# Attention probabilities staged through a DMA for single-pass fp32r transposes, with a new interleaving of attention steps

A Trainium2 kernel in Tile, reviewed for correctness before it was run.

## The reference

~~~python
import jax, jax.numpy as jnp
from jax import lax
import numpy as np
D_MODEL = 1024
BATCH = 1
SEQ = 256
DEPTH = 2
N_A_LAYERS = DEPTH // 2
N_B_LAYERS = DEPTH - N_A_LAYERS
D_FF = 2816
D_RNN = 1344
N_LRU_BLOCKS = 16
LRU_BLOCK = D_RNN // N_LRU_BLOCKS
CONV_WIDTH = 4
LRU_C = 8.0
N_HEADS = 16
HEAD_DIM = 64
D_ATTN = N_HEADS * HEAD_DIM
Q_BLOCK = 128
EPS = 1e-6
kernel_name = "yoco_rglru_forgetting_attention_macaron"
def rms_norm(x, g):
    xf = x.astype(jnp.float32)
    y = xf * lax.rsqrt(jnp.mean(xf * xf, axis=-1, keepdims=True) + EPS)
    return (y * g.astype(jnp.float32)).astype(x.dtype)
def swiglu(x, w_gate, w_up, w_down):
    return (jax.nn.silu(x @ w_gate) * (x @ w_up)) @ w_down
def causal_depthwise_conv(x, w, b):
    S = x.shape[1]
    xp = jnp.pad(x, ((0, 0), (CONV_WIDTH - 1, 0), (0, 0)))
    y = b
    for k in range(CONV_WIDTH):
        y = y + xp[:, k:k + S] * w[k]
    return y
def rg_lru(x, w_a, b_a, w_x, b_x, lam):
    Bn, S, _ = x.shape
    xb = x.reshape(Bn, S, N_LRU_BLOCKS, LRU_BLOCK)
    r = jax.nn.sigmoid(jnp.einsum('bsnc,ncd->bsnd', xb, w_a).reshape(Bn, S, D_RNN) + b_a)
    i = jax.nn.sigmoid(jnp.einsum('bsnc,ncd->bsnd', xb, w_x).reshape(Bn, S, D_RNN) + b_x)
    log_a = -LRU_C * r.astype(jnp.float32) * jax.nn.softplus(-lam.astype(jnp.float32))
    a = jnp.exp(log_a)
    u = jnp.sqrt(-jnp.expm1(2.0 * log_a)) * (i * x).astype(jnp.float32)
    def combine(c1, c2):
        a1, b1 = c1
        a2, b2 = c2
        return a1 * a2, a2 * b1 + b2
    _, h = lax.associative_scan(combine, (a, u), axis=1)
    return h.astype(x.dtype)
def recurrent_block(x, w_in, conv_w, conv_b, w_a, b_a, w_x, b_x, lam, w_out):
    gx = x @ w_in
    gate, rec = gx[..., :D_RNN], gx[..., D_RNN:]
    rec = causal_depthwise_conv(rec, conv_w, conv_b)
    rec = rg_lru(rec, w_a, b_a, w_x, b_x, lam)
    return (jax.nn.gelu(gate) * rec) @ w_out
def shared_kv(h, g, w_kv, w_f, b_f):
    Bn, S, _ = h.shape
    hn = rms_norm(h, g)
    kv = (hn @ w_kv).reshape(Bn, S, 2, N_HEADS, HEAD_DIM)
    k = kv[:, :, 0].transpose(0, 2, 1, 3)
    v = kv[:, :, 1].transpose(0, 2, 1, 3)
    log_f = jax.nn.log_sigmoid((hn @ w_f + b_f).astype(jnp.float32))
    c = jnp.cumsum(log_f, axis=1).transpose(0, 2, 1)
    return k, v, c
def forgetting_attention(xq, w_q, w_o, k, v, c):
    Bn, S, _ = xq.shape
    q = (xq @ w_q).reshape(Bn, S, N_HEADS, HEAD_DIM).transpose(0, 2, 1, 3) * (HEAD_DIM ** -0.5)
    outs = []
    for blk in range(S // Q_BLOCK):
        q0 = blk * Q_BLOCK
        end = q0 + Q_BLOCK
        logits = jnp.einsum('bhqd,bhkd->bhqk', q[:, :, q0:end], k[:, :, :end]).astype(jnp.float32)
        logits = logits + c[:, :, q0:end, None] - c[:, :, None, :end]
        qpos = q0 + jnp.arange(Q_BLOCK)
        kpos = jnp.arange(end)
        logits = jnp.where(kpos[None, :] <= qpos[:, None], logits, -jnp.inf)
        p = jax.nn.softmax(logits, axis=-1).astype(v.dtype)
        outs.append(jnp.einsum('bhqk,bhkd->bhqd', p, v[:, :, :end]))
    o = jnp.concatenate(outs, axis=2).transpose(0, 2, 1, 3).reshape(Bn, S, D_ATTN)
    return o @ w_o
def setup_inputs(seed: int = 0) -> dict:
    key = jax.random.key(seed)
    ks = iter(jax.random.split(key, 40))
    f32 = jnp.float32
    def nrm(shape, fan_in):
        return jax.random.normal(next(ks), shape, f32) * (fan_in ** -0.5)
    def gain(shape):
        return 1.0 + 0.05 * jax.random.normal(next(ks), shape, f32)
    def small(shape):
        return 0.02 * jax.random.normal(next(ks), shape, f32)
    L, NA, NB = DEPTH, N_A_LAYERS, N_B_LAYERS
    x = jax.random.normal(next(ks), (BATCH, SEQ, D_MODEL), f32)
    u = jax.random.uniform(next(ks), (NA, D_RNN), f32, minval=0.9, maxval=0.999)
    a0 = u ** (1.0 / LRU_C)
    rg_lambda = jnp.log(a0) - jnp.log1p(-a0)
    return {
        "x": x,
        "ffn1_pre_g": gain((L, D_MODEL)),
        "ffn1_w_gate": nrm((L, D_MODEL, D_FF), D_MODEL),
        "ffn1_w_up": nrm((L, D_MODEL, D_FF), D_MODEL),
        "ffn1_w_down": nrm((L, D_FF, D_MODEL), D_FF),
        "ffn1_post_g": gain((L, D_MODEL)),
        "mix_pre_g": gain((L, D_MODEL)),
        "mix_post_g": gain((L, D_MODEL)),
        "ffn2_pre_g": gain((L, D_MODEL)),
        "ffn2_w_gate": nrm((L, D_MODEL, D_FF), D_MODEL),
        "ffn2_w_up": nrm((L, D_MODEL, D_FF), D_MODEL),
        "ffn2_w_down": nrm((L, D_FF, D_MODEL), D_FF),
        "ffn2_post_g": gain((L, D_MODEL)),
        "rg_w_in": nrm((NA, D_MODEL, 2 * D_RNN), D_MODEL),
        "rg_conv_w": nrm((NA, CONV_WIDTH, D_RNN), CONV_WIDTH),
        "rg_conv_b": small((NA, D_RNN)),
        "rg_w_a": nrm((NA, N_LRU_BLOCKS, LRU_BLOCK, LRU_BLOCK), LRU_BLOCK),
        "rg_b_a": small((NA, D_RNN)),
        "rg_w_x": nrm((NA, N_LRU_BLOCKS, LRU_BLOCK, LRU_BLOCK), LRU_BLOCK),
        "rg_b_x": small((NA, D_RNN)),
        "rg_lambda": rg_lambda,
        "rg_w_out": nrm((NA, D_RNN, D_MODEL), D_RNN),
        "kv_norm_g": gain((D_MODEL,)),
        "w_kv": nrm((D_MODEL, 2 * D_ATTN), D_MODEL),
        "w_fgate": nrm((D_MODEL, N_HEADS), D_MODEL),
        "b_fgate": jax.random.uniform(next(ks), (N_HEADS,), f32, minval=1.0, maxval=4.0),
        "attn_w_q": nrm((NB, D_MODEL, D_ATTN), D_MODEL),
        "attn_w_o": nrm((NB, D_ATTN, D_MODEL), D_ATTN),
    }
def reference(x, ffn1_pre_g, ffn1_w_gate, ffn1_w_up, ffn1_w_down, ffn1_post_g,
              mix_pre_g, mix_post_g,
              ffn2_pre_g, ffn2_w_gate, ffn2_w_up, ffn2_w_down, ffn2_post_g,
              rg_w_in, rg_conv_w, rg_conv_b, rg_w_a, rg_b_a, rg_w_x, rg_b_x, rg_lambda, rg_w_out,
              kv_norm_g, w_kv, w_fgate, b_fgate, attn_w_q, attn_w_o):
    h = x
    k = v = c = None
    for layer in range(DEPTH):
        if layer == N_A_LAYERS:
            k, v, c = shared_kv(h, kv_norm_g, w_kv, w_fgate, b_fgate)
        f = swiglu(rms_norm(h, ffn1_pre_g[layer]), ffn1_w_gate[layer], ffn1_w_up[layer], ffn1_w_down[layer])
        h = h + 0.5 * rms_norm(f, ffn1_post_g[layer])
        hn = rms_norm(h, mix_pre_g[layer])
        if layer < N_A_LAYERS:
            j = layer
            m = recurrent_block(hn, rg_w_in[j], rg_conv_w[j], rg_conv_b[j], rg_w_a[j], rg_b_a[j],
                                rg_w_x[j], rg_b_x[j], rg_lambda[j], rg_w_out[j])
        else:
            j = layer - N_A_LAYERS
            m = forgetting_attention(hn, attn_w_q[j], attn_w_o[j], k, v, c)
        h = h + rms_norm(m, mix_post_g[layer])
        f = swiglu(rms_norm(h, ffn2_pre_g[layer]), ffn2_w_gate[layer], ffn2_w_up[layer], ffn2_w_down[layer])
        h = h + 0.5 * rms_norm(f, ffn2_post_g[layer])
    return h
_drawn_inputs = setup_inputs
def setup_inputs(seed=0):
    import zlib
    import numpy as np
    out = dict(_drawn_inputs(seed))
    spreads = {}
    factors = {'rg_b_a': 8.0, 'rg_b_x': 8.0}
    for name, (base, spread) in spreads.items():
        noise = np.random.default_rng([zlib.crc32(name.encode()), seed]).standard_normal(out[name].shape)
        drawn = base * np.exp(spread * noise) if base else spread * noise
        out[name] = __import__('jax').numpy.asarray(drawn.astype(out[name].dtype))
    for name, factor in factors.items():
        out[name] = (out[name] * factor).astype(out[name].dtype)
    return out
~~~

## The kernel before

This version passed the check below.

Parts that the change does not touch are left out, as marked.

~~~python
import math
from contextlib import ExitStack
import concourse.bass as bass
import concourse.tile as tile
from concourse import mybir
from concourse.masks import make_identity
from concourse._compat import with_exitstack
F32 = mybir.dt.float32
F32R = mybir.dt.float32r
BF16 = mybir.dt.bfloat16
AF = mybir.ActivationFunctionType
ALU = mybir.AluOpType
AX = mybir.AxisListType
P = 128
D = 1024
S = 256
DFF = 2816
DRNN = 1344
BLK = 84
RT = 126
NRT = 11
NH = 16
HD = 64
EPS = 1e-6
RAW = 5
WB = 9
HT = 5
LAG = 7
MID = 4
NEG = -1e30
LOAD = 1.9
LATE = 4.0
SHARE = 0.8
# ... lines 34 to 36 left out
def trunk_kernel(ctx: ExitStack, tc: tile.TileContext, A: dict, out: bass.AP):
# ... lines 38 to 40 left out
    cpool = ctx.enter_context(tc.tile_pool(name="const", bufs=1))
    wpool = ctx.enter_context(tc.tile_pool(name="w", bufs=1))
    hpool = ctx.enter_context(tc.tile_pool(name="h", bufs=1))
    spool = ctx.enter_context(tc.tile_pool(name="small", bufs=4))
    psum = ctx.enter_context(tc.tile_pool(name="psum", bufs=1, space=bass.MemoryType.PSUM))
    dram = ctx.enter_context(tc.tile_pool(name="dram", bufs=1, space=bass.MemoryType.DRAM))
# ... lines 47 to 50 left out
    def mmbank():
        return psum.tile([P, 512], F32, tag="mm", name=nm("mm"), bufs=4)
    def gtbank():
        return psum.tile([P, 512], F32, tag="gt", name=nm("gt"), bufs=2)
    def trbank():
        return psum.tile([P, 512], F32, tag="tr", name=nm("tr"), bufs=2)
# ... lines 57 to 82 left out
    h = [hpool.tile([P, D], F32, tag=f"h{t}", name=f"h{t}") for t in range(2)]
    def load_h(t, a, b, q=nc.sync):
        q.dma_start(h[t][:, a * P:b * P], A["x"][0, t * P:(t + 1) * P, a * P:b * P])
    grow0 = spool.tile([P, 512], F32, tag="junk", name="grow0", bufs=1)[:16, :P]
    nc.scalar.dma_start(grow0, A["ffn1_pre_g"].rearrange("l (k p) -> (l k) p", p=P))
    ident = cpool.tile([P, P], F32, name="ident")
    make_identity(nc, ident)
    identr = cpool.tile([P, P], F32R, name="identr")
    nc.vector.tensor_copy(identr, ident)
    mhalf = cpool.tile([P, 1], F32, name="mhalf")
    nc.gpsimd.memset(mhalf, -0.5)
    warm = cpool.tile([P, 1], F32, name="warm")
    nc.scalar.activation(warm, mhalf, AF.Silu)
    def keep_busy(n):
        ps = trbank()
        for _ in range(n):
            nc.tensor.matmul(ps, nc.const_aps.tensor(1.0, (P, P), BF16), nc.const_aps.tensor(1.0, (P, 512), BF16),
                             start=True, stop=True)
    gT = cpool.tile([P, 56], F32, name="gT")
    def gains_T(rows, n, c):
        tp = trbank()
        nc.tensor.transpose(tp[:, :n], rows, ident[:n, :n])
        nc.vector.tensor_scalar(gT[:, c:c + n], tp[:, :n], 32.0, None, ALU.mult)
    GI = {("ffn1", 0): 0, ("ffn1", 1): 8, ("mix", 0): 16, ("mix", 1): 24,
          ("ffn2", 0): 32, ("ffn2", 1): 40, "kv": 48}
    xhi = hpool.tile([P, 8, S], F32R, name="xhi")
    xlo = hpool.tile([P, 8, S], F32R, name="xlo")
# ... lines 110 to 115 left out
    def new_raw():
        return wpool.tile([P, 1024], F32, tag="raw", name=nm("raw"), bufs=RAW)
# ... lines 118 to 127 left out
    def split(rawv, parts, n, pieces=1, pin=False):
        u = Unit()
        hi = wpool.tile([P, 1024], F32R, tag="whi", name=nm("whi"), bufs=WB)
        lo = wpool.tile([P, 1024], F32R, tag="wlo", name=nm("wlo"), bufs=WB)
# ... lines 132 to 140 left out
    def mm3(ps, xh, xl, wh, wl, first, last):
        tensor_work(3 * wh.shape[1])
        nc.tensor.matmul(ps, xh, wh, start=first, stop=False)
        nc.tensor.matmul(ps, xh, wl, start=False, stop=False)
        nc.tensor.matmul(ps, xl, wh, start=False, stop=last)
    def mm3w(ps, wh, wl, xh, xl, first, last):
        tensor_work(3 * xh.shape[1])
        nc.tensor.matmul(ps, wh, xh, start=first, stop=False)
        nc.tensor.matmul(ps, wh, xl, start=False, stop=False)
        nc.tensor.matmul(ps, wl, xh, start=False, stop=last)
    def rstd_of(ss, n, f=1.0, add=nc.gpsimd):
        v = spool.tile([P, 1], F32, tag="nv", name=nm("nv"))
        add.tensor_scalar(v, ss[:, 0:1], ss[:, 1:2] if n == 2 else 0.0, D * EPS * f * f, ALU.add, ALU.add)
        r = spool.tile([P, 1], F32, tag="rstd", name=nm("rstd"), bufs=8)
        nc.gpsimd.tensor_tensor(r, v, mhalf, ALU.pow)
        return r
    def square_sum(src, acc, f=1.0):
        junk = spool.tile([P, D], BF16, tag="junk", name=nm("junk"), bufs=1)
        nc.scalar.activation(junk[:, :src.shape[1]], src, AF.Square, scale=f, accum_out=acc)
    def new_ss():
        return spool.tile([P, 2], F32, tag="ss", name=nm("ss"))
    def to_tp(src, n):
        tp = gtbank()
        for j in range(4):
            nc.tensor.transpose(tp[:, j * P:(j + 1) * P], src[:, n * 512 + j * P:n * 512 + (j + 1) * P], ident)
        return tp
    def x_upper(tp, dest, n):
        gi, xh, xl = dest
        xg = hpool.tile([P, 4, P], F32, tag="t1", name=nm("xg"), bufs=2)
        g = gT[:, gi + 4 * n:gi + 4 * n + 4].unsqueeze(2).to_broadcast([P, 4, P])
        nc.vector.tensor_tensor(xg, tp.rearrange("p (a b) -> p a b", a=4), g, ALU.mult)
        nc.scalar.activation(xh[:, 4 * n:4 * n + 4, :], xg, AF.Copy)
        return xg
# ... lines 174 to 198 left out
    def enter(t, dests, pf, gb, half, last=False, normed=False, wait=3):
        f = 1.0 / 16 if half else 1.0 / 32
        ss = new_ss()
        t1 = []
        urgent = tc.high_priority()
        urgent.__enter__()
        for n in range(2):
            square_sum(pf[n], ss[:, n:n + 1], f)
        for n in range(2):
            if n == 1 and last:
                r = rstd_of(ss, 2, f, nc.vector)
            t1.append(hpool.tile([P, 512], F32, tag="t1", name=nm("t1"), bufs=2))
            nc.vector.tensor_tensor(t1[n], pf[n], gb[:, n * 512:(n + 1) * 512], ALU.mult)
        if not last:
            r = rstd_of(ss, 2, f)
# ... lines 214 to 218 left out
        for c, m, q in pieces:
            hn = h[t][:, c:c + m]
            for a in range(c, c + m, 512):
                n = min(m, 512)
                nc.vector.scalar_tensor_tensor(h[t][:, a:a + n], t1[a // 512][:, a % 512:a % 512 + n], r[:, 0:1],
                                               h[t][:, a:a + n], ALU.mult, ALU.add)
            if last:
# ... lines 226 to 237 left out
        def normed_x():
# ... lines 239 to 243 left out
            for n in range(2):
                hn.append(hpool.tile([P, 512], F32, tag="t1", name=nm("hn"), bufs=2))
                nc.vector.tensor_scalar(hn[n], h[t][:, n * 512:(n + 1) * 512], rs[t][:, 0:1], None, ALU.mult)
            def go():
                tps = []
                for n in range(2):
                    tp = gtbank()
                    for j in range(4):
                        nc.tensor.transpose(tp[:, j * P:(j + 1) * P], hn[n][:, j * P:(j + 1) * P], ident)
                    tps.append(tp)
                to_x_tiles(tps, dests[0])
            defer(6, go)
# ... lines 256 to 260 left out
    def gain_bcast(src):
        gb = hpool.tile([P, D], F32, tag="gb", name=nm("gb"), bufs=1)
# ... lines 263 to 268 left out
    OPEN = 4
# ... lines 270 to 386 left out
    def ffn_items(pool_of, wg, wu, wd, post_g, next_dests, last=False, normed=False):
        hid = {}
        sil = {}
        box = {}
        def hid_tiles(t):
            if t not in hid:
                hid[t] = (pool_of().tile([P, 22, P], F32R, tag=f"hhi{t}", name=nm("hhi"), bufs=1),
                          pool_of().tile([P, 22, P], F32R, tag=f"hlo{t}", name=nm("hlo"), bufs=1))
            return hid[t]
        def post_gate(c0, nn):
            def f(t, ps):
                s = pool_of().tile([P, 512], F32, tag="sil", name=nm("sil"), bufs=2)
# ... lines 399 to 401 left out
        def post_up(c0, nn):
            alone = nn < 512
            made = []
            def f(t, ps):
                hh, hl = hid_tiles(t)
                s = sil[t][:, :nn]
                pr = pool_of().tile([P, 512], F32, tag="prod", name=nm("prod"), bufs=2)
                nc.vector.scalar_tensor_tensor(pr[:, :nn], ps, rs[t][:, 0:1], s, ALU.mult, ALU.mult)
                if alone:
                    moved = pool_of().tile([P, 512], F32R, tag="sil", name=nm("prr"), bufs=2)
                else:
                    moved = hpool.tile([P, 512], F32R, tag="t1", name=nm("prr"), bufs=2)
                nc.sync.dma_start(moved[:, :nn].bitcast(F32), pr[:, :nn])
                made.append((moved, hh, hl))
                if alone or t == 1:
                    todo = list(made)
                    made.clear()
                    defer(HT, lambda: [hidden_T(*m) for m in todo])
            def hidden_T(moved, hh, hl):
                tp = trbank()
                for j in range(nn // P):
                    nc.tensor.transpose(tp[:, j * P:(j + 1) * P].bitcast(F32R), moved[:, j * P:(j + 1) * P], identr)
                k0 = c0 // P
                hv = hh[:, k0:k0 + nn // P, :].rearrange("p a b -> p (a b)")
                lv = hl[:, k0:k0 + nn // P, :].rearrange("p a b -> p (a b)")
                nc.scalar.activation(hv, tp[:, :nn], AF.Copy)
                nc.vector.tensor_tensor(lv, tp[:, :nn], hv.bitcast(F32), ALU.subtract)
            return f
        i0 = len(items)
# ... lines 431 to 438 left out
        def load_gb():
            box["gb"] = gain_bcast(post_g)
        ahead(i0 + 24, load_gb)
        def post_down(t, accs):
            enter(t, next_dests(t), accs, box["gb"], True, last, normed)
        row_items(wd, [P] * 22, lambda t, k: (hid[t][0][:, k, :], hid[t][1][:, k, :]), post_down, 4 if last else 2)
        return i0
# ... lines 446 to 448 left out
    def open_pool(key, name):
        cm = tc.tile_pool(name=name, bufs=1, reuse_waits="tile")
        pools[key] = cm.__enter__()
        return cm
    def other_gains():
        grow = spool.tile([P, 512], F32, tag="junk", name="grow", bufs=1)[:40, :P]
        for i, name in enumerate(("mix_pre_g", "ffn2_pre_g")):
            nc.gpsimd.dma_start(grow[16 * i:16 * i + 16, :], A[name].rearrange("l (k p) -> (l k) p", p=P))
        nc.gpsimd.dma_start(grow[32:40, :], A["kv_norm_g"].rearrange("(k p) -> k p", p=P))
        defer(5, lambda: gains_T(grow, 40, 16))
    def log1p_into(dst, e, pool, shape, tag):
        d = pool.tile(shape, F32, name=nm(tag))
        s = pool.tile(shape, F32, name=nm(tag))
        q = pool.tile(shape, F32, name=nm(tag))
        w = pool.tile(shape, F32, name=nm(tag))
# ... lines 464 to 472 left out
    rw_cm = tc.tile_pool(name="rgw", bufs=1)
    rw = rw_cm.__enter__()
    NP = 8 * NRT
    prow = rw.tile([NP, RT], F32, name="prow")
    par = rw.tile([RT, NP], F32, name="par")
    hb = rw.tile([RT, 2 * NRT], F32, name="hb")
    la = rw.tile([RT, NRT], F32, name="la")
    ex = rw.tile([RT, NRT], F32, name="ex")
    sp = rw.tile([RT, NRT], F32, name="sp")
    sp2 = rw.tile([RT, NRT], F32, name="sp2")
    sp4 = rw.tile([RT, NRT], F32, name="sp4")
    def rg_params_load():
        nc.gpsimd.memset(prow, 0.0)
        rows = [A["rg_conv_w"][0, i] for i in range(4)] + [A[n][0] for n in ("rg_conv_b", "rg_b_a", "rg_b_x", "rg_lambda")]
        for i, r in enumerate(rows):
            nc.gpsimd.dma_start(prow[i * NRT:i * NRT + 10, :], r[:10 * RT].rearrange("(t p) -> t p", p=RT))
            nc.gpsimd.dma_start(prow[i * NRT + 10:i * NRT + 11, :BLK], r[10 * RT:].rearrange("(t p) -> t p", p=BLK))
    def rg_params():
        tp = trbank()
        nc.tensor.transpose(tp[:RT, :NP], prow, ident[:NP, :NP])
        nc.vector.tensor_copy(par, tp[:RT, :NP])
        nc.vector.tensor_scalar(hb, par[:, 5 * NRT:7 * NRT], 0.5, None, ALU.mult)
        lam = par[:, 7 * NRT:8 * NRT]
# ... lines 496 to 509 left out
    GCOLS = [(0, 512), (512, 512), (1024, DRNN - 1024)]
# ... lines 511 to 517 left out
    def add_gate_unit(g, k0, kn):
# ... lines 519 to 521 left out
        def work(t, u):
# ... lines 523 to 528 left out
            if k0 + kn == 8:
                if t not in toks:
                    toks[t] = pools["r"].tile([P, DRNN], F32, name=f"tok{t}")
# ... lines 532 to 569 left out
    def conv(p, ps):
# ... lines 571 to 573 left out
        xc = pools["r"].tile([RT, 2, S], F32, tag="xc", name=nm("xc"), bufs=4)
# ... lines 575 to 586 left out
    def gw_unit(p):
        tl, w = tiles_of(p), pw(p)
        m = len(tl)
        n = m * RT if m == 2 else BLK
        box = {}
        def prep():
            v = box["w"] = rw.tile([P, 1024], F32, tag="gy", name=nm("gw"), bufs=6)[:w, :2 * m * n]
            nc.gpsimd.memset(v, 0.0)
            for g, name in enumerate(("rg_w_a", "rg_w_x")):
                src = A[name][0]
# ... lines 597 to 604 left out
        def work():
            wv, xc = box["w"], xcs[p]
            flush(("c", p))
            if p >= 3:
                flush(("y", (p - 3) // 2))
            ps = [gtbank() for _ in range(m)]
            def gate(g, j, k, rows, start, stop):
                o = g * m * n + k * n + j * RT
                nc.tensor.matmul(ps[j][:w, g * S:(g + 1) * S], wv[rows, o:o + w], xc[rows, k, :], start=start, stop=stop,
                                 skip_group_check=True)
            for g in range(2):
# ... lines 616 to 622 left out
            th[p] = [pools["r"].tile([RT, 2, S], F32, tag=f"th{g}", name=nm("th"), bufs=3) for g in range(2)]
# ... lines 624 to 631 left out
    def after_gates(p):
        tl, w = tiles_of(p), pw(p)
        m = len(tl)
        z, b, xc = th[p][0][:w, :m, :], th[p][1][:w, :m, :], xcs[p][:w, :m, :]
        box = {}
        def zz():
            if p % 2 == 0:
                tt[p // 2] = pools["r"].tile([RT, 4, S], F32, tag="tt", name=nm("tt"), bufs=3)
            t_ = box["t"] = tt[p // 2][:, 2 * (p % 2):2 * (p % 2) + 2, :]
            for (dst, f, c) in ((t_, AF.Tanh, sp2), (th[p][0], AF.Exp, sp4)):
                for j, i in enumerate(tl):
                    nc.scalar.activation(dst[:w, j, :], th[p][0][:w, j, :], f, bias=c[:w, i:i + 1], scale=c[:w, i:i + 1])
            nc.vector.scalar_tensor_tensor(xc, b, 1.0, xc, ALU.add, ALU.mult)
        def newton():
            nc.vector.tensor_scalar(z, z, 0.5, 0.5, ALU.mult, ALU.add)
            nc.vector.scalar_tensor_tensor(b, box["t"][:w, :m, :], 1.0, z, ALU.add, ALU.mult)
        def newton2():
            nc.vector.scalar_tensor_tensor(b, b, 2.0, z, ALU.subtract, ALU.mult)
# ... lines 650 to 654 left out
    def batch(g):
# ... lines 656 to 673 left out
        def gate_T(t):
            tok = toks[t][:, 4 * g * RT:]
            tp = tps[t] = trbank()
            for j in range(len(pairs) * 2 if g < 2 else 3):
                w = width(4 * g + j)
                nc.tensor.transpose(tp[:w, j * P:(j + 1) * P], tok[:, j * RT:j * RT + w], ident)
        def product(t):
            y = ys[t] = pools["r"].tile([RT, 4, P], F32, tag="y", name=nm("y"), bufs=2)
            if t == 0:
                yy[g] = [rw.tile([P, 1024], F32R, tag="gy", name=nm("y"), bufs=6).rearrange("p (t a b) -> p t a b", t=2, a=4)
                         for _ in range(2)]
            for (a, b, w) in parts_of(g):
                tp = tps[t][:w, a * P:b * P].rearrange("p (a b) -> p a b", a=b - a)
                nc.vector.tensor_tensor(y[:w, a:b, :], tp, tt[g][:w, a:b, t * P:(t + 1) * P], ALU.mult)
                nc.scalar.activation(yy[g][0][:w, t, a:b, :], y[:w, a:b, :], AF.Copy)
        def low(t):
# ... lines 690 to 718 left out
    RG_ORDER = ("0g0 0g1 0g2 0g3 0g4 0g5 0g6 0g7 1g0 1g1 r0 1g2 r1 gw0 1g3 1g4 r2 gw1 1g5 1g6 r3 gw2 1g7 "
                "0g8 0g9 0g10 r4 gw3 r5 1g8 gw4 1g9 1g10 gw5").split()
    OUT_ORDER = [0] * 8 + [1] * 6 + [0] * 3 + [1] * 5
# ... lines 722 to 736 left out
    def dests_l1(t):
        zx[t] = (pools["f"].tile([P, 22, P], F32R, tag=f"hhi{t}", name=nm("zhi"), bufs=1),
                 pools["f"].tile([P, 22, P], F32R, tag=f"hlo{t}", name=nm("zlo"), bufs=1))
# ... lines 740 to 742 left out
    def kv_tiles():
        lp = ctx.enter_context(tc.tile_pool(name="kv", bufs=1, reuse_waits="tile"))
        kv["kT"] = lp.tile([P, NH // 2, S], F32, name="kT")
        kv["v"] = [lp.tile([P, D], F32, name=f"v{t}") for t in range(2)]
        kv["lf"] = [lp.tile([P, NH + 8], F32, name=f"lf{t}")[:, :NH] for t in range(2)]
        kv["cq"] = [lp.tile([P, NH], F32, name=f"cq{t}") for t in range(2)]
        kv["bfb"] = lp.tile([P, NH], F32, name="bfb")
        kv["triu"] = lp.tile([P, P], F32, name="triu")
        kv["one"] = lp.tile([P, 32], F32, name="one")[:, :1]
        kv["bias0"] = lp.tile([P, NH, P], F32, name="bias0")
        kv["rows"] = dram.tile([NH, S], F32, name="crows")
        kv["bias1"] = dram.tile([P, NH, S], F32, name="bias1d")
    def kv_constants():
        keep = tc.keep_in_program_order
        triu = kv["triu"]
        keep(nc.gpsimd.dma_start(kv["bfb"], A["b_fgate"].partition_broadcast(P)))
        keep(nc.gpsimd.memset(triu, 1.0))
        keep(nc.gpsimd.affine_select(out=triu, in_=triu, compare_op=ALU.is_ge, fill=0.0, base=0,
                                     pattern=[[1, P]], channel_multiplier=-1))
        keep(nc.gpsimd.memset(kv["one"], 1.0))
    def only_earlier(v):
        tc.keep_in_program_order(
            nc.gpsimd.affine_select(out=v, in_=v, compare_op=ALU.is_ge, fill=NEG, base=0,
                                    pattern=[[0, 4], [-1, P]], channel_multiplier=1))
    def key_rows(v, h0, nh, k):
        tc.keep_in_program_order(nc.gpsimd.dma_start(v, kv["rows"][h0:h0 + nh, k * P:(k + 1) * P].partition_broadcast(P)))
    parts_of_bias = {}
    def bias_rows(i):
        def f():
            if i == 0:
                key_rows(kv["bias1"][:, :, :P], 0, NH, 0)
            v = parts_of_bias[i] = pools["f"].tile([P, 512], F32, tag="sil", name=nm("bp"), bufs=2).rearrange(
# ... lines 775 to 777 left out
    def bias_part(i):
        def f():
            v = parts_of_bias.pop(i)
            only_earlier(v)
            tc.keep_in_program_order(nc.gpsimd.dma_start(kv["bias1"][:, 4 * i:4 * i + 4, P:], v))
        return f
    def att_rows():
        tc.keep_in_program_order(nc.scalar.activation(warm, mhalf, AF.Exp))
        tc.keep_in_program_order(nc.gpsimd.dma_start(att["bias1"], kv["bias1"]))
    def heads_T(pool, ps, t, n, scale, dst, tag, bufs):
        tok = pool.tile([P, 512], F32, tag=tag, name=nm("htok"), bufs=bufs)
        with tc.high_priority():
            nc.vector.tensor_scalar(tok, ps, rs[t][:, 0:1], scale, ALU.mult, ALU.mult)
        def turn():
            tp = trbank()
            for j in range(4):
                nc.tensor.transpose(tp[:, j * P:(j + 1) * P], tok[:, j * P:(j + 1) * P], ident)
            with tc.high_priority():
                nc.scalar.activation(dst[:, 4 * n:4 * n + 4, :], tp.rearrange("p (a b) -> p a b", a=4), AF.Copy)
        defer(2, turn)
    def post_k(n):
        return lambda t, ps: heads_T(pools["f"], ps, t, n, 1.0, kv["kT"][:, :, t * P:(t + 1) * P], "prod", 2)
    def post_f(t, ps):
        fp = pools["f"]
        z = fp.tile([P, NH], F32, tag="z", name=nm("z"), bufs=2)
        az = fp.tile([P, NH], F32, tag="az", name=nm("az"), bufs=2)
        lp = fp.tile([P, NH], F32, tag="lp", name=nm("lp"), bufs=2)
        nc.vector.scalar_tensor_tensor(z, ps, rs[t][:, 0:1], kv["bfb"], ALU.mult, ALU.add)
        nc.scalar.activation(az, z, AF.Abs)
        nc.scalar.activation(az, az, AF.Tanh, scale=0.5)
        def rest():
            log1p_into(lp, az, fp, [P, NH], "l1")
            nc.vector.tensor_scalar(lp, lp, math.log(2.0), None, ALU.subtract)
            nc.vector.tensor_scalar(z, z, 0.0, -1.0, ALU.min, ALU.mult)
            nc.vector.tensor_tensor(kv["lf"][t], z, lp, ALU.subtract)
            defer(15, lambda: running(t))
        rest()
    def running(t):
        pc, pq = gtbank(), gtbank()
        one = kv["one"].to_broadcast([P, P])
        if t == 1:
            nc.tensor.matmul(pc[:NH, :P], kv["lf"][0], one, start=True, stop=False)
        nc.tensor.matmul(pc[:NH, :P], kv["lf"][t], kv["triu"], start=t == 0, stop=True)
        if t == 1:
            nc.tensor.matmul(pq[:, :NH], one, kv["lf"][0], start=True, stop=False)
        nc.tensor.matmul(pq[:, :NH], kv["triu"], kv["lf"][t], start=t == 0, stop=True)
        ct = pools["f"].tile([NH, P], F32, name=f"c{t}")
        nc.vector.tensor_copy(ct, pc[:NH, :P])
        nc.vector.tensor_copy(kv["cq"][t], pq[:, :NH])
        nc.gpsimd.dma_start(kv["rows"][:, t * P:(t + 1) * P], ct)
        if t == 0:
            for h0 in range(0, NH, 4):
                v = kv["bias0"][:, h0:h0 + 4, :]
                key_rows(v, h0, 4, 0)
                defer(30 + h0, lambda v=v: only_earlier(v))
    def z_x(t, k):
        return zx[t][0][:, k, :], zx[t][1][:, k, :]
    VCOLS = [(0, 344), (344, 340), (684, 340)]
    def v_items(c0, n, extra):
        nn = n + extra
        acc = {}
        for k0 in range(0, 8, 2):
            def prep(k0=k0):
                raw = new_raw()
                v = raw[:, :2 * nn].rearrange("p (k n) -> p k n", k=2)
                rows = slice(k0 * P, (k0 + 2) * P)
                nc.sync.dma_start(v[:, :, :n], A["w_kv"][rows, D + c0:D + c0 + n].rearrange("(k p) n -> p k n", p=P))
                if extra:
                    nc.sync.dma_start(v[:, :, n:], A["w_fgate"][rows, :].rearrange("(k p) n -> p k n", p=P))
                return split(raw[:, :2 * nn], P, 2 * nn)
            def work(t, u, k0=k0):
                if k0 == 0:
                    acc[t] = mmbank()
                ps = acc[t][:, :nn]
                for j in range(2):
                    k = k0 + j
                    mm3(ps, *z_x(t, k), u.hi[:, j * nn:(j + 1) * nn], u.lo[:, j * nn:(j + 1) * nn], k == 0, k == 7)
                if k0 == 6:
                    if extra:
                        post_f(t, ps[:, n:])
                    nc.scalar.activation(kv["v"][t][:, c0:c0 + n], ps[:, :n], AF.Copy, scale=rs[t][:, 0:1])
            items.append((prep, work))
    for i, (c0, n) in enumerate(VCOLS):
        v_items(c0, n, NH if i == 0 else 0)
    for n in range(2):
        proj_items(A["w_kv"], n * 512, 512, z_x, post_k(n))
    n_kv = len(items)
    ffn_items(lambda: pools["f"], A["ffn1_w_gate"][1], A["ffn1_w_up"][1], A["ffn1_w_down"][1], A["ffn1_post_g"][1],
              std_dests(GI[("mix", 1)]))
    n_ffn3 = len(items)
    for i in range(4):
        ahead(n_ffn3 - 18 + 4 * i, bias_rows(i))
        ahead(n_ffn3 - 15 + 4 * i, bias_part(i))
    items[n_ffn2:n_kv + 4] = items[n_kv:n_kv + 4] + items[n_ffn2:n_kv]
    att = {}
    def att_tiles():
        ap = pools["a"]
        att["q"] = [ap.tile([P, NH // 2, P], F32, name=f"qT{t}") for t in range(2)]
        att["bias1"] = ap.tile([P, NH, S], F32, name="bias1")
        att["oh"] = [ap.tile([P, 8, P], F32R, name=f"oh{t}") for t in range(2)]
        att["ol"] = [ap.tile([P, 8, P], F32R, name=f"ol{t}") for t in range(2)]
    def attention(t):
        ap = pools["a"]
        nk = t + 1
        per = 4 // nk
        bias = kv["bias0"] if t == 0 else att["bias1"]
        w = nk * P
        box = {}
        G = NH // per
        def logits(hg):
            if hg % 2:
                return
            h0 = hg * per
            ps = [gtbank() for _ in range(2)]
            def logit(hd):
                j = (hd - h0) // 2
                return ps[hd % 2][:, j * w:(j + 1) * w]
            for hd in range(h0, h0 + 2 * per):
                r = slice(hd % 2 * HD, (hd % 2 + 1) * HD)
                nc.tensor.matmul(logit(hd), att["q"][t][r, hd // 2, :], kv["kT"][r, hd // 2, :w], start=True, stop=True,
                                 skip_group_check=True)
            if h0 % 8 == 0:
                box["sm"] = spool.tile([P, 8], F32, tag="sm", name=nm("sm"))
            for g in (hg, hg + 1):
                hds = range(g * per, (g + 1) * per)
                mx = spool.tile([P, 8], F32, tag="mx", name=nm("mx"))
                pe = ap.tile([P, per, w], F32, tag="pe", name=nm("pe"), bufs=3)
                for j, hd in enumerate(hds):
                    nc.vector.tensor_tensor_reduce(pe[:, j, :], logit(hd), bias[:, hd, :], -1.0, -NEG, ALU.add, ALU.min,
                                                   mx[:, j:j + 1])
                cq = kv["cq"][t][:, h0 + (g - hg) * per:h0 + (g - hg) * per + per]
                nm_q = mx[:, 4:]
                nc.vector.tensor_tensor(nm_q[:, :per], mx[:, :per], cq, ALU.add)
                nc.vector.tensor_tensor(nm_q[:, :per], nm_q[:, :per], cq, ALU.subtract)
                for j, hd in enumerate(hds):
                    nc.scalar.activation(pe[:, j, :], pe[:, j, :], AF.Exp, bias=nm_q[:, j:j + 1], scale=-1.0,
                                         accum_out=box["sm"][:, hd % 8:hd % 8 + 1])
                box["pe", g], box["s", g] = pe, box["sm"][:, hds[0] % 8:hds[0] % 8 + per]
        def norm(hg):
            pe, sm = box["pe", hg], box["s", hg]
            nc.vector.reciprocal(sm, sm)
            nc.vector.tensor_tensor(pe, pe, sm.unsqueeze(2).to_broadcast([P, per, nk * P]), ALU.mult)
        def turn(hg):
            tp = trbank()
            pev = box["pe", hg].rearrange("p a b -> p (a b)")
            for j in range(4):
                nc.tensor.transpose(tp[:, j * P:(j + 1) * P], pev[:, j * P:(j + 1) * P], ident)
            pT = box["pT", hg] = ap.tile([P, 4, P], F32, tag="pT", name=nm("pT"), bufs=4)
            nc.scalar.activation(pT.rearrange("p a b -> p (a b)"), tp, AF.Copy)
        def values(hg):
            hds = range(hg * per, (hg + 1) * per)
            if hds[0] % 8 == 0:
                box["po"] = mmbank()
            po, pT = box["po"].rearrange("p (a b) -> p a b", a=4), box["pT", hg]
            for j in range(0, per, 2):
                for k in range(nk):
                    for s in range(2):
                        hd = hds[j + s]
                        nc.tensor.matmul(po[s * HD:(s + 1) * HD, hd % 8 // 2, :], kv["v"][k][:, hd * HD:(hd + 1) * HD],
                                         pT[:, (j + s) * nk + k, :], start=k == 0, stop=k == nk - 1)
            if hds[-1] % 8 == 7:
                b = hds[-1] // 8
                oh_v = att["oh"][t][:, 4 * b:4 * b + 4, :].rearrange("p a b -> p (a b)")
                ol_v = att["ol"][t][:, 4 * b:4 * b + 4, :].rearrange("p a b -> p (a b)")
                nc.scalar.activation(oh_v, box["po"], AF.Copy)
                nc.vector.tensor_tensor(ol_v, box["po"], oh_v.bitcast(F32), ALU.subtract)
        return {c: [lambda i=i, f=f: f(i) for i in range(G)] for c, f in zip("lntv", (logits, norm, turn, values))}
    def post_q(n):
        return lambda t, ps: heads_T(pools["a"], ps, t, n, HD ** -0.5, att["q"][t], "pT", 4)
    for n in range(2):
        proj_items(A["attn_w_q"][0], n * 512, 512, main_x, post_q(n))
    n_q[0] = len(items)
    row_items(A["attn_w_o"][0], [P] * 8, lambda t, k: (att["oh"][t][:, k, :], att["ol"][t][:, k, :]),
              lambda t, accs: enter(t, [main_dest(GI[("ffn2", 1)], t)], accs, gbox["mix1"], False, wait=4),
              rows0=1, late=True)
    ahead(n_q[0] + 2, load_gb("mix1", A["mix_post_g"][1]))
    n_att = len(items)
    ffn_items(lambda: pools["f"], A["ffn2_w_gate"][1], A["ffn2_w_up"][1], A["ffn2_w_down"][1], A["ffn2_post_g"][1],
              lambda t: None, last=True)
    ATT_ORDER = ("0 0 0 0 0 0 0 l0 0 1 n0 l0 1 1 t0 n0 1 l0 v0 1 t0 n0 l0 1 v0 n0 1 t0 l1 1 v0 t0 n1 l1 0 v0 "
                 "n1 l1 t1 0 n1 l1 t1 0 n1 l1 v1 v1 t1 0 n1 l1 t1 0 n1 l1 v1 v1 t1 0 n1 l1 t1 0 n1 v1 v1 0 t1 1 "
                 "t1 v1 1 v1 1 1 1 1 1 1")
    def half(t, i):
        slot(t, i)
        state["ab"[t]] = i + 1
    begin = tc.manual_schedule()
    begin.__enter__()
    raws = [new_raw() for _ in range(OPEN)]
    def load_w(i, a, b, q=nc.sync):
        q.dma_start(raws[i][:, a * 512:b * 512].rearrange("p (k n) -> p k n", k=b - a),
                          A["ffn1_w_gate"][0, (2 * i + a) * P:(2 * i + b) * P, :512].rearrange("(k p) n -> p k n", p=P))
    load_h(0, 0, 2)
    for s, q in ((0, nc.sync), (256, nc.scalar)):
        q.dma_start(raws[0][:, s:s + 256], A["ffn1_w_gate"][0, :P, s:s + 256])
    load_w(0, 1, 2)
    load_h(1, 0, 2, nc.scalar)
    load_h(0, 2, 4)
    load_h(1, 2, 4)
    load_w(1, 0, 1)
    load_w(1, 1, 2)
    load_h(0, 4, 8)
    load_w(2, 0, 2)
    load_h(1, 4, 8)
    load_w(3, 0, 2)
    parts = [[wpool.tile([P, 1024], F32R, tag=s, name=nm(s), bufs=WB) for s in ("whi", "wlo")] for _ in range(OPEN)]
    def w_up(i, a, b, dve=False):
        c = slice(a * 512, b * 512)
        if dve:
            nc.vector.tensor_copy(parts[i][0][:, c], raws[i][:, c])
        else:
            nc.scalar.activation(parts[i][0][:, c], raws[i][:, c], AF.Copy)
    def w_lo(i, a, b):
        c = slice(a * 512, b * 512)
        nc.vector.tensor_tensor(parts[i][1][:, c], raws[i][:, c], parts[i][0][:, c].bitcast(F32), ALU.subtract)
    tps = {}
    def turn(t, a, b, bank):
        for k in range(a, b):
            tps[t, k] = bank[:, (k - a) * P:(k - a + 1) * P]
            nc.tensor.transpose(tps[t, k], h[t][:, k * P:(k + 1) * P], ident)
    def x_up(t, a, b):
        for k in range(a, b):
            nc.scalar.activation(xhi[:, k, t * P:(t + 1) * P], tps[t, k], AF.Copy,
                                 scale=gT[:, k:k + 1])
    def x_lo(t, a, b):
        for k in range(a, b):
            nc.vector.scalar_tensor_tensor(xlo[:, k, t * P:(t + 1) * P], tps[t, k],
                                           gT[:, k:k + 1], xhi[:, k, t * P:(t + 1) * P].bitcast(F32),
                                           ALU.mult, ALU.subtract)
    def products(t, i, order):
        for c in order.split():
            j = int(c[0])
            k = 2 * i + j
            tensor_work(512)
            nc.tensor.matmul(first_acc[t], main_x(t, k)[c[2] == "l"], parts[i][c[1] == "l"][:, j * 512:(j + 1) * 512],
                             start=k == 0 and c[1:] == "uu", stop=k == 7 and c == order.split()[-1])
    early = [mmbank() for _ in range(2)]
    first_acc.extend(mmbank() for _ in range(2))
    keep_busy(6)
    gains_T(grow0, 16, 0)
    turn(0, 0, 1, gtbank())
    turn(0, 1, 2, gtbank())
    keep_busy(2)
    x_up(0, 0, 2)
    w_up(0, 0, 1, dve=True)
    x_lo(0, 0, 1)
    w_lo(0, 0, 1)
    products(0, 0, "0uu")
    keep_busy(2)
    turn(1, 0, 1, early[0])
    turn(1, 1, 2, early[1])
    products(0, 0, "0ul 0lu")
    x_up(1, 0, 1)
    w_up(0, 1, 2)
    x_lo(1, 0, 1)
    x_lo(0, 1, 2)
    products(1, 0, "0uu 0lu 0ul")
    x_up(1, 1, 2)
    products(0, 0, "1uu")
    w_lo(0, 1, 2)
    x_lo(1, 1, 2)
    products(1, 0, "1uu")
    turn(0, 2, 4, trbank())
    turn(1, 2, 4, trbank())
    products(0, 0, "1ul 1lu")
    products(1, 0, "1lu 1ul")
    x_up(0, 2, 4)
    w_up(1, 0, 1)
    x_lo(0, 2, 4)
    x_up(1, 2, 4)
    w_lo(1, 0, 1)
    x_lo(1, 2, 4)
    w_up(1, 1, 2)
    w_lo(1, 1, 2)
    products(0, 1, "0uu 0ul")
    products(1, 1, "0uu")
    products(0, 1, "0lu")
    products(1, 1, "0lu 0ul")
    products(0, 1, "1uu 1ul")
    turn(0, 4, 8, gtbank())
    products(1, 1, "1uu 1ul")
    products(0, 1, "1lu")
    products(1, 1, "1lu")
    w_up(2, 0, 2)
    x_up(0, 4, 8)
    w_lo(2, 0, 2)
    turn(1, 4, 8, gtbank())
    x_lo(0, 4, 8)
    products(0, 2, "0uu 1uu 0lu 1lu 0ul 1ul")
    x_up(1, 4, 8)
    w_up(3, 0, 2)
    x_lo(1, 4, 8)
    w_lo(3, 0, 2)
    products(1, 2, "0uu 1uu 0lu 1lu 0ul 1ul")
    products(0, 3, "0uu 1uu 0ul 1ul 0lu 1lu")
    products(1, 3, "0uu 1uu 0lu 1lu 0ul 1ul")
    state["p"] = OPEN
    for i in range(OPEN):
        landed[i] = split_at[i] = pace["t"] - 3.0
    for i in range(2):
        prepare_next(True)
    stat(0)
    stat(1)
    for i in range(2):
        prepare_next(True)
    begin.__exit__(None, None, None)
    for i in range(OPEN):
        units[i] = Unit()
        half(0, i)
        half(1, i)
    tc.no_sync_barrier()
    defer(8, other_gains)
    defer(12, rg_params_load)
# ... lines 1090 to 1121 left out
    nxt = [n_ffn3, n_ffn3]
    for c in ATT_ORDER.split():
        if c[0] in "lntv":
            with tc.high_priority():
# ... lines 1126 to 1136 left out
_INS = ['x', 'ffn1_pre_g', 'ffn1_w_gate', 'ffn1_w_up', 'ffn1_w_down', 'ffn1_post_g', 'mix_pre_g', 'mix_post_g',
# ... lines 1138 to 1140 left out
_OUTS = [((1, 256, 1024), 'float32')]
def kernel(**inputs):
# ... lines 1143 to 1149 left out
    for name in _INS:
        a = _np.ascontiguousarray(inputs[name])
        arrays[f"in_{name}_dram"] = a
        args[name] = nc.dram_tensor(f"in_{name}_dram", a.shape, _mybir.dt.from_np(a.dtype), kind="ExternalInput").ap()
    outs = []
    for i, (shape, dtype) in enumerate(_OUTS):
        dt = _mybir.dt.from_np(_np.dtype(dtype))
        outs.append(nc.dram_tensor(f"out_{i}_dram", shape, dt, kind="ExternalOutput").ap())
# ... lines 1158 to 1163 left out
~~~

## The change

The softmax weights of each head group are transposed on the TensorEngine before the value product. The change copies the normalised weights with a GpSimd-queue DMA into an `F32R` tile, so that the transposes run in the fp32r format against `identr`, as the feed-forward path already does. The staging tile uses the existing `t1` tag with two slots. `ATT_ORDER` is rewritten so that each DMA has time to land, and so that at most two staged groups are alive at once.

~~~diff
--- before.py
+++ after.py
@@ -916,13 +916,15 @@
         def norm(hg):
             pe, sm = box["pe", hg], box["s", hg]
             nc.vector.reciprocal(sm, sm)
             nc.vector.tensor_tensor(pe, pe, sm.unsqueeze(2).to_broadcast([P, per, nk * P]), ALU.mult)
+            moved = box["moved", hg] = hpool.tile([P, 512], F32R, tag="t1", name=nm("per"), bufs=2)
+            nc.gpsimd.dma_start(moved.bitcast(F32), pe.rearrange("p a b -> p (a b)"))
         def turn(hg):
             tp = trbank()
-            pev = box["pe", hg].rearrange("p a b -> p (a b)")
+            moved = box["moved", hg]
             for j in range(4):
-                nc.tensor.transpose(tp[:, j * P:(j + 1) * P], pev[:, j * P:(j + 1) * P], ident)
+                nc.tensor.transpose(tp[:, j * P:(j + 1) * P].bitcast(F32R), moved[:, j * P:(j + 1) * P], identr)
             pT = box["pT", hg] = ap.tile([P, 4, P], F32, tag="pT", name=nm("pT"), bufs=4)
             nc.scalar.activation(pT.rearrange("p a b -> p (a b)"), tp, AF.Copy)
         def values(hg):
             hds = range(hg * per, (hg + 1) * per)
@@ -953,11 +955,11 @@
     ahead(n_q[0] + 2, load_gb("mix1", A["mix_post_g"][1]))
     n_att = len(items)
     ffn_items(lambda: pools["f"], A["ffn2_w_gate"][1], A["ffn2_w_up"][1], A["ffn2_w_down"][1], A["ffn2_post_g"][1],
               lambda t: None, last=True)
-    ATT_ORDER = ("0 0 0 0 0 0 0 l0 0 1 n0 l0 1 1 t0 n0 1 l0 v0 1 t0 n0 l0 1 v0 n0 1 t0 l1 1 v0 t0 n1 l1 0 v0 "
-                 "n1 l1 t1 0 n1 l1 t1 0 n1 l1 v1 v1 t1 0 n1 l1 t1 0 n1 l1 v1 v1 t1 0 n1 l1 t1 0 n1 v1 v1 0 t1 1 "
-                 "t1 v1 1 v1 1 1 1 1 1 1")
+    ATT_ORDER = ("0 0 0 0 0 0 0 l0 l0 0 1 n0 1 n0 1 l0 l0 1 t0 n0 1 t0 v0 n0 1 v0 l1 l1 t0 1 n1 t0 v0 1 n1 l1 l1 v0 0 "
+                 "t1 0 n1 t1 n1 0 l1 l1 v1 v1 0 t1 n1 0 t1 n1 l1 l1 v1 v1 0 t1 n1 0 t1 n1 0 v1 v1 1 1 t1 1 t1 1 v1 v1 "
+                 "1 1 1 1")
     def half(t, i):
         slot(t, i)
         state["ab"[t]] = i + 1
     begin = tc.manual_schedule()
~~~

## The check

The check is the build for the chip, then a run in the instruction-level simulator with its race detector on. The run must end, and the outputs must be finite and agree with the reference within bounds. The ways it can end:

A. it passes
B. a data race: two accesses to the same memory (SBUF, PSUM or DRAM) that nothing orders, a PSUM bank conflict among them
C. a semaphore race: a wait that different increments can meet, or an increment or clear that is not ordered with a wait and can change what the wait sees
D. deadlock or hang: instructions wait on each other for ever, whether the build finds the cycle, the simulator stops, or the run times out
E. NaN or inf turns up in an output or on the way
F. wrong values: finite, but they differ from the reference by more than the check allows
G. a read of memory that was never written or still holds another tile's data, or an access out of bounds
H. the build refuses the kernel: no space, an operand or instruction that the hardware rules do not allow, or a check of the builder such as low-precision accumulation
I. the chip stops the program with an error

## The review, before the run

**Staging tile `moved`.** It is written by `nc.gpsimd.dma_start(moved.bitcast(F32), ...)` and read by the four transposes in `turn`. Both are Tile accesses to one tile, so Tile generates the wait on DMA completion. The source `pe` is `[P, per, w]`, which is 4×128 for t=0 and 2×256 for t=1. Both give 512 contiguous fp32 values. Source and destination are both seen as F32, so the DMA performs no cast.

**fp32r rules.** `hidden_T` already does the same thing: a DMA into an F32R tile through a bitcast, `tp[...].bitcast(F32R)` as output, `identr`, then an F32 read of the bank. That path takes a low part from the transposed bits and passed the check. All 512 columns of the bank are written before the ACT copy.

**Counts in `ATT_ORDER`.** There are 16 `0` and 16 `1`, four each of l0/n0/t0/v0, and eight each of l1/n1/t1/v1. Within each group the order l, n, t, v holds. The first of each `l` pair does both groups and the second returns at once.

**Slots of `t1` (2).** The sequence is n0(0), n0(1), t0(0), n0(2), t0(1), n0(3), t0(2), n1(0), t0(3), n1(1), t1(0), n1(2) and so on to n1(7) after t1(5). Two staged tiles are live at most, and each new one follows the turn that frees its slot.

The doubtful point is the sixteenth `0`, which should call `enter(0)` while groups 6 and 7 hold both slots. Its two `t1` tiles wait for turns 6 and 7, which come later in program order.

Those turns need only their DMA, a `tr` bank and `identr`. Their `pT` slots (4) are freed by v1(2) and v1(3), which come earlier. At 1(9) the `mm` demand is two old accumulators, one `po` and two new ones, five against four banks. The blocked accumulator feeds neither turn. Tile may move ready work past a blocked write, so no cycle closes. No `moved` tile is first written after `enter(0)`.

**Slots of `pe` (3).** The last reader is now the DMA in `norm`. Both tiles of a pair are normed before the next pair is written, so a later pair waits only on earlier work.

**Query readiness.** `heads_T` defers its turn by 2. Before l0(0) there are still three slots after the fourth `0`. Before l0(2) three slots follow the eighth `0`. Before l1(4) three `0` slots follow the eighth `1`.

Before l1(0), however, only 1(5) and 1(6) follow 1(4). The old order had three slots there. A deferral of 2 that counts slots runs by the second one, so the write should still precede the read. The body of `defer` is not shown, so this margin deserves the least trust. One more slot of delay would make the logits read an unwritten `att["q"][1]`.

**Output projection.** 0(9) comes after v0(3). 1(9) to 1(12) use k=0..3, written by v1(3). 1(13) onward use k=4..7 and follow v1(7). This assumes one k row per item, which matches 8 query items plus 8 rows.

**PSUM.** `values` opens `po` at v1(0) and v1(4) and closes each three groups later, as before. `logits` still takes both `gt` banks and releases them after its reductions. No new bank sharing appears.

**Reuse races.** The next write of `pe` and the next write of a `t1` slot wait on all accessors of the old tile, the DMA included. The GpSimd engine itself touches no PSUM here, in keeping with the Trainium skill's PSUM page.

**Space and numerics.** A `t1` tile stays at 2 KiB per partition, so no SBUF is added. The values are the same softmax weights, and `reciprocal` and the masking are unchanged.

Chances: A 81%, B 2%, C 1%, D 5%, E 1%, F 2%, G 5%, H 3%, I 0%.

Forecast: A

## The result

The version deadlocked.

~~~text
DeadlockException: Deadlock detected!
Tile gb_1534_7601 (needed by I-7602, InstDMACopy from kernel.py::263) is waiting for a slot of tag 'gb' of pool 'h' (bufs=1); all of that tag's slots are held by gb_1305_6608.
Tile whi_1412_7069 (needed by I-7071, InstActivation from kernel.py::134) is waiting for a slot of tag 'whi' of pool 'w' (bufs=9); all of that tag's slots are held by whi_1277_6442, whi_1301_6588, whi_1307_6612, whi_1311_6628, whi_1357_6848, whi_1364_6875, whi_1375_6919, whi_1381_6942, whi_1393_6997.
Tile mm_1410_7060 (needed by I-7064, InstMatmult from kernel.py::143) is waiting for a slot of tag 'mm' of pool 'psum' (bufs=4); all of that tag's slots are held by mm_1351_6819, mm_1352_6820, mm_1408_7050, mm_1409_7059.
Tile t1_1404_7040 (needed by I-7041, InstTensorTensor from kernel.py::211) is waiting for a slot of tag 't1' of pool 'h' (bufs=2); all of that tag's slots are held by per_1397_7010, per_1400_7027.
Tile raw_1438_7176 (needed by I-7177, InstDMACopy from kernel.py::123) is waiting for a slot of tag 'raw' of pool 'w' (bufs=5); all of that tag's slots are held by raw_1411_7067, raw_1414_7079, raw_1419_7098, raw_1432_7142, raw_1435_7164.
If the tiles on a line above must be live at the same time, raise bufs= for their tag or give some of them another tag.
  line 1160, in kernel: with _tile.TileContext(nc) as tc:
~~~

## The repair

A later version passed the same check. Against the failing version:

~~~diff
--- before.py
+++ after.py
@@ -911,19 +911,21 @@
                 nc.vector.tensor_tensor(nm_q[:, :per], nm_q[:, :per], cq, ALU.subtract)
                 for j, hd in enumerate(hds):
                     nc.scalar.activation(pe[:, j, :], pe[:, j, :], AF.Exp, bias=nm_q[:, j:j + 1], scale=-1.0,
                                          accum_out=box["sm"][:, hd % 8:hd % 8 + 1])
                 box["pe", g], box["s", g] = pe, box["sm"][:, hds[0] % 8:hds[0] % 8 + per]
         def norm(hg):
             pe, sm = box["pe", hg], box["s", hg]
             nc.vector.reciprocal(sm, sm)
             nc.vector.tensor_tensor(pe, pe, sm.unsqueeze(2).to_broadcast([P, per, nk * P]), ALU.mult)
-            moved = box["moved", hg] = hpool.tile([P, 512], F32R, tag="t1", name=nm("per"), bufs=2)
+            late = t == 1 and hg >= G - 2
+            moved = box["moved", hg] = (ap.tile([P, 512], F32R, tag="pT", name=nm("per"), bufs=4) if late else
+                                        hpool.tile([P, 512], F32R, tag="t1", name=nm("per"), bufs=2))
             nc.gpsimd.dma_start(moved.bitcast(F32), pe.rearrange("p a b -> p (a b)"))
         def turn(hg):
             tp = trbank()
             moved = box["moved", hg]
             for j in range(4):
                 nc.tensor.transpose(tp[:, j * P:(j + 1) * P].bitcast(F32R), moved[:, j * P:(j + 1) * P], identr)
             pT = box["pT", hg] = ap.tile([P, 4, P], F32, tag="pT", name=nm("pT"), bufs=4)
             nc.scalar.activation(pT.rearrange("p a b -> p (a b)"), tp, AF.Copy)
         def values(hg):
~~~

## Why

The fault is the pair of lines added to `norm`, taken with where `ATT_ORDER` puts the last `0`. `norm` now stages every group in `hpool.tile([P, 512], F32R, tag="t1", ...)`. The tag has two slots, and `enter` needs two tiles of the same tag.

For t=1, `per` is 2, so there are eight groups. The end of the order, numbered, reads: n1(6), 0(15), t1(5), n1(7), 0(16), v1(4), v1(5), 1(9), 1(10), t1(6), 1(11), t1(7). The sixteenth `0` finishes the first row tile's output projection and calls `enter(0)`.

The tile names fit this trip by trip:
- `per_1397` is n1(6).
- 1398 and 1399 are the `tr` bank and `pT` tile of t1(5), and `per_1400` is n1(7).
- `enter(0)` takes 1401 for `ss`, 1402 and 1403 for the two `junk` tiles, and `t1_1404` for its first product (line 211).
- Numbers 1405 to 1407 are the second `t1`, `nv` and `rstd`.
- `mm_1408` is `po`, opened at v1(4). `mm_1409` and `mm_1410` are the two accumulators of 1(9).

Slots of `t1`: the holders `per_1397` and `per_1400` come first in code and the waiter `t1_1404` after them. The transposes that would free the holders, t1(6) and t1(7), come later still. So `enter(0)` waits on code that follows it.

Banks of `mm`: the holders `mm_1351` and `mm_1352` are the older accumulator pair, which fits the t=0 projection. The waiter is `mm_1410`, needed by I-7064, a `mm3` matmul (line 143). Five banks are wanted and there are four.
- `mm_1408` is read out only at v1(7), and `mm_1409` only when the t=1 projection ends.
- So only the old pair can free a bank, and its last readers are the two multiplies in `enter(0)`, the first of which waits for `t1_1404`.

The ring closes if t1(6) and t1(7), which stand behind I-7064 in code on the same engine, do not get past it. The exception shows that neither was scheduled, since either would have freed a `t1` slot.

The `whi`, `raw` and `gb` lines fit as consequences. Weight tiles and the `mix1` gain are kept for t=1 work and the entries that cannot finish.

The repair's `late` condition selects t=1 and `hg >= G - 2`, which is groups 6 and 7, and stages them in tag `pT` with four slots. The `t1` tiles before `enter(0)` are then groups 4 and 5, whose turns t1(4) and t1(5) precede it. The `t1` tiles of `enter(0)` now wait on earlier code, and `enter(0)` frees the banks for 1(9).

In `pT`, groups 4 and 5's `pT` tiles and the two late staging tiles make four at n1(7). The `pT` tiles of t1(6) and t1(7) reuse slots that v1(4) and v1(5) free earlier in code. This is a cure: the backward wait is gone, and the later version passed. The order string and the bank count are unchanged, so the five-against-four demand remains but now resolves. No line of the repair is unrelated.

The evidence does not settle exactly what kept t1(6) behind I-7064. Neither `tr` nor `pT` is listed as a waiting tag, and `row_items` and most of the driver loop are left out above. Program order on the TensorE is the simplest reading, although the printed part of the driver loop opens `with tc.high_priority():` for the attention steps. Moving t1(6) and t1(7) ahead of the last `0` is another possible repair, not run.

## On a chip

The build stops with the exception, so no program exists to run on a chip. Had these waits been emitted with t1(6) and t1(7) behind I-7064 on the TensorE, they would be an unsatisfiable set of dependencies, which the Trainium skill's page "Debugging Trainium Hangs" names as a cause of kernel hangs. No chip run is shown.

## The review in hindsight

The review reached the exact place. It wrote that the sixteenth `0` calls `enter(0)` "while groups 6 and 7 hold both slots", that the turns "come later in program order", and that `mm` demand is "five against four banks". It then closed the matter with "Tile may move ready work past a blocked write, so no cycle closes."

That step took a permission for a guarantee. Nothing printed, the `with tc.high_priority():` of the driver loop included, showed that the turns would be moved past the blocked matmul of 1(9).

It looked at what the turns need: the DMA, a `tr` bank, `identr` and `pT`. It did not follow the case in which they stay behind the blocked accumulator on their engine. In `ATT_ORDER`, 1(9) and 1(10) precede t1(6), and both are TensorE matmuls. The fifth bank they want is freed only by `enter(0)`, which waits for those turns.

The remark that no `moved` tile is first written after `enter(0)` did not bear on this wait. Least trust then went to the `defer` margin, and D got 5%.

## What to carry to other kernels

When a staging tile joins an existing tag, list every user of that tag in code order and check that each tile, of the old users as well as the new one, takes a slot whose readers come earlier in the code. Where a waiter's slot is freed only by later code, treat it as a deadlock until shown otherwise; that the scheduler may reorder ready work does not close it. Count the other short tags at the same point, because a five-against-four bank demand can join the slot wait into a ring.
